# A change to a kernel

A Trainium2 kernel in raw Bass. Each change is traced through the code before it is run; then its result is given, and at the end why.

## The inputs

From the reference program:

~~~python
D_MODEL = 1024
BATCH = 1
SEQ = 1024
DEPTH = 1
MEM_LEN = 256
CONV_CH = D_MODEL // 4
CONV_K = 3
DIFF_HEADS = 4
DIFF_QK_DIM = D_MODEL // 16
DIFF_V_DIM = 2 * DIFF_QK_DIM
MEM_HEADS = 4
MEM_HEAD_DIM = D_MODEL // 16
DIFF_QK_TOTAL = DIFF_HEADS * 2 * DIFF_QK_DIM
DIFF_V_TOTAL = DIFF_HEADS * DIFF_V_DIM
MEM_TOTAL = MEM_HEADS * MEM_HEAD_DIM
IN_WIDTH = 3 * CONV_CH + 2 * DIFF_QK_TOTAL + DIFF_V_TOTAL + MEM_TOTAL
MIX_WIDTH = CONV_CH + DIFF_V_TOTAL + MEM_TOTAL
IN_SPLITS = (CONV_CH, 2 * CONV_CH, 3 * CONV_CH,
             3 * CONV_CH + DIFF_QK_TOTAL,
             3 * CONV_CH + 2 * DIFF_QK_TOTAL,
             3 * CONV_CH + 2 * DIFF_QK_TOTAL + DIFF_V_TOTAL)
N_BUCKETS = 32
MAX_DISTANCE = 128
Q_BLOCK = 128
N_EXPERTS = 32
TOP_K = 4
D_EXPERT = D_MODEL
SWIGLU_ALPHA = 1.702
SWIGLU_LIMIT = 7.0
EXPERT_BLOCK = 128
EPS = 1e-5
NEG = -1e30
kernel_name = "hymba_conv_diffattn_mem_moe_block"
_drawn_inputs = setup_inputs
def setup_inputs(seed: int = 0) -> dict:
    key = jax.random.key(seed)
    ks = jax.random.split(key, 20)
    f32 = jnp.float32
    L, D = DEPTH, D_MODEL
    nrm = lambda k, shape, s: jax.random.normal(k, shape, f32) * s
    gain = lambda k, shape: 1.0 + 0.01 * jax.random.normal(k, shape, f32)
    return {
        "x": jax.random.normal(ks[0], (BATCH, SEQ, D), f32),
        "mem": jax.random.normal(ks[1], (BATCH, MEM_LEN, D), f32),
        "rel_bias": nrm(ks[2], (N_BUCKETS, DIFF_HEADS), 0.5),
        "attn_norm_g": gain(ks[3], (L, D)),
        "w_mix_in": nrm(ks[4], (L, D, IN_WIDTH), D ** -0.5),
        "conv_w": nrm(ks[5], (L, CONV_K, CONV_CH), CONV_K ** -0.5),
        "lambda_qk": nrm(ks[6], (L, 4, DIFF_QK_DIM), 0.1),
        "diff_subln_g": gain(ks[7], (L, DIFF_V_DIM)),
        "mem_norm_g": gain(ks[8], (L, D)),
        "w_mem_kv": nrm(ks[9], (L, D, 2 * MEM_TOTAL), D ** -0.5),
        "w_mix_out": nrm(ks[10], (L, MIX_WIDTH, D), MIX_WIDTH ** -0.5),
        "ffn_norm_g": gain(ks[11], (L, D)),
        "router_w": nrm(ks[12], (L, D, N_EXPERTS), D ** -0.5),
        "router_b": nrm(ks[13], (L, N_EXPERTS), 0.01),
        "w_gate_up": nrm(ks[14], (L, N_EXPERTS, D, 2 * D_EXPERT), D ** -0.5),
        "b_gate_up": nrm(ks[15], (L, N_EXPERTS, 2 * D_EXPERT), 0.01),
        "w_down": nrm(ks[16], (L, N_EXPERTS, D_EXPERT, D), D_EXPERT ** -0.5),
        "b_down": nrm(ks[17], (L, N_EXPERTS, D), 0.01),
        "final_norm_g": gain(ks[18], (D,)),
    }
def setup_inputs(seed=0):
    import zlib
    import numpy as np
    out = dict(_drawn_inputs(seed))
    spreads = {}
    factors = {'diff_subln_g': 19.639,
     'mem_norm_g': 23.475,
     'b_gate_up': 34.859,
     'b_down': 118.953,
     'final_norm_g': 193.134,
     'ffn_norm_g': 5.739,
     'router_b': 19.197}
    for name, (base, spread) in spreads.items():
        noise = np.random.default_rng([zlib.crc32(name.encode()), seed]).standard_normal(out[name].shape)
        drawn = base * np.exp(spread * noise) if base else spread * noise
        out[name] = __import__('jax').numpy.asarray(drawn.astype(out[name].dtype))
    for name, factor in factors.items():
        out[name] = (out[name] * factor).astype(out[name].dtype)
    return out
~~~

## The kernel

This version passes the check below. Parts that the changes do not touch are left out, as marked.

~~~python
import math
from contextlib import ExitStack
import numpy as np
import concourse.bass as bass
from concourse import mybir
f32 = mybir.dt.float32
f32r = mybir.dt.float32r
bf16 = mybir.dt.bfloat16
i32 = mybir.dt.int32
u32 = mybir.dt.uint32
ALU = mybir.AluOpType
ACT = mybir.ActivationFunctionType
AX = mybir.AxisListType
P = 128
D = 1024
S = 1024
KD = D // P
NT = S // P
HALF = 512
# ... lines 20 to 23 left out
UW = 256
EXPERTS = 32
TOPK = 4
# ... lines 27 to 31 left out
ALPHA = 1.702
LIMIT = 7.0
SCALE = QK ** -0.5
SLOTS = 12
PHASE1_SLOTS = 4
CAP = 256
# ... lines 38 to 40 left out
HI_SLOTS = 4
LEAD = 3
UNITS = (("g", 0, 0), ("g", 0, 1), ("u", 0, 0), ("u", 0, 1), ("g", 1, 0), ("g", 1, 1), ("u", 1, 0), ("u", 1, 1),
         ("d", 0, 0), ("d", 1, 0), ("d", 0, 1), ("d", 1, 1))
SHORT = P // 2
LIST = EXPERTS * S
LIST_PAD = P
ROWS = S + P
# ... lines 49 to 57 left out
def hymba_kernel(nc, a, out):
    ctx = ExitStack()
    with ctx:
        def sb(name, shape, dt=f32):
            return ctx.enter_context(nc.sbuf_tensor(name, shape, dt))
        def sem(name):
            return ctx.enter_context(nc.semaphore(name))
# ... lines 65 to 67 left out
        acc_d = nc.dram_tensor("residual_rows", (ROWS, D), f32, kind="Internal").ap()
        list_d = nc.dram_tensor("expert_lists", (LIST + LIST_PAD, 2), f32, kind="Internal").ap()
        with ExitStack() as early_ctx:
            def early_sb(name, shape):
                return early_ctx.enter_context(nc.sbuf_tensor(name, shape, f32r))
# ... lines 73 to 77 left out
            mem_r = early_sb("mem_there", [P, 3072])
            w_hi_r = early_sb("w_hi", [P, 2, KD * UW])
        ring = sb("weight_ring", [P, SLOTS, KD * UW])
        mixT = sb("mixT_hT", [P, KD, S])
        r_v = sb("region_v", [P, 4096])
        r_bias = sb("region_bias", [P, 4096])
        r_mem = sb("region_mem", [P, 3072])
        work = sb("work", [P, 6144])
        def final_tile(t):
            return ring[:, t // 2, D * (t % 2):D * (t % 2) + D]
        def slot(s):
            return ring[:, s, :].rearrange("p (k c) -> p k c", k=KD)
        def home(u):
            return (u + PHASE1_SLOTS) % SLOTS
        def arrived(u, it):
            before = 4 if home(u) < PHASE1_SLOTS else 0
            return it * 16 + 16 * (before + 1)
# ... lines 95 to 118 left out
        kmT = r_mem[:, 2048:2560].rearrange("p (c t) -> p c t", t=MEM)
        vm = r_mem[:, 2560:3072].rearrange("p (m n) -> p m n", m=2)
        wk = work[:, :].rearrange("p (s n) -> p s n", n=1024)
        xg = work[:, 0:BLOCKS * D].rearrange("p (b n) -> p b n", b=BLOCKS)
# ... lines 123 to 133 stand in the diff
        def w_low_part(u):
            at = home(u)
            if at < PHASE1_SLOTS:
                return w_lo_r[:, at, :]
# ... lines 138 to 141 left out
        ident = sb("ident", [P, P])
# ... lines 143 to 149 left out
        lam_in = r_mem[:, 0:4 * QK]
        lam = sb("lam", [P, 8])
        sub_g = sb("sub_g", [P, VD])
# ... lines 153 to 160 stand in the diff
        eps = sb("eps", [P, 1])
        limits = sb("limits", [P, 2])
        ssq = sb("ssq", [P, 10])
# ... lines 164 to 184 left out
        top_e = sb("top_e", [P, NT, TOPK])
# ... lines 186 to 191 left out
        iota_e = sb("iota_e", [P, EXPERTS])
        iota_ei = sb("iota_ei", [P, EXPERTS], i32)
        place = sb("place", [P, EXPERTS])
        dest_j = sb("dest_j", [P, TOPK, EXPERTS])
        dest_f = sb("dest_f", [P, NT, TOPK])
        dest_i = sb("dest_i", [P, NT, TOPK], i32)
        pay = sb("pay", [P, NT, TOPK, 2])
# ... lines 199 to 204 left out
        table_f = sb("table_f", [64, 3])
        table = sb("table", [3, 64], i32)
# ... lines 207 to 210 left out
        ps = ctx.enter_context(nc.psum_tensor("ps", [P, 8, 512], f32))
        names = (
# ... lines 213 to 215 left out
            "ms_done", "ms_max", "ms_exp", "ms_prob", "ms_turned", "ms_t_act", "ms_t_dve", "ms_av", "ms_out",
            "ds_done", "ds_read", "ds_exp", "ds_diff", "ds_turned", "ds_t_act", "ds_av", "ds_out", "ds_sq", "o_std_made",
            "e_y", "e_oT", "e_high", "e_split", "e_mix", "e_x2", "e_x2_sq", "e_xn", "e_hT", "e_hT_act", "e_hT_dve",
# ... lines 219 to 225 stand in the diff
        s = {n: sem(n) for n in names}
        s_x = [sem(f"x_in{n}") for n in range(10)]
# ... lines 228 to 233 stand in the diff
        s_final = [sem(f"final_in{n}") for n in range(NT)]
        s_fout = sem("final_out")
        s_gf = sem("final_gain_in")
        s_fsq = sem("final_std")
        s_fdone = sem("final_done")
# ... lines 239 to 255 left out
        def group_dest(g):
# ... lines 257 to 269 left out
            to, first = (qT, 3) if u < 5 else (kT, 5)
            return to[:, 2 * (u - first) + x, HALF * half:HALF * half + HALF]
        def group_source(g):
            bank = ps[:, g % 8, :]
# ... lines 274 to 313 left out
        def _(sp):
# ... lines 315 to 349 left out
            sp.dma_start(line_d[:, 0:S], line).then_inc(s["line_out"], 16)
            sp.wait_ge(s["consts_made"], 1)
            sp.dma_start(line_d[:, S:LINE], line_neg[:, :]).then_inc(s["line_out"], 16)
# ... lines 353 to 355 left out
            sp.dma_start(rows_d, bass.AP(line_d.tensor, P - 1, [[LINE, HEADS], [-1, P], [1, S]])).then_inc(s["rows_out"], 16)
# ... lines 357 to 365 left out
            def unit_source(e, u):
                side, c, half = UNITS[u]
                col = HALF * c + (D if side == "u" else 0)
                w = w_dn if side == "d" else w_gu
                return w[:, bass.ds(e, 1), 4 * half:4 * half + 4, col:col + HALF].rearrange("p e k n -> p (e k) n")
# ... lines 371 to 380 stand in the diff
            sp.wait_ge(s["ds_av"], NT * HEADS)
            sp.dma_start(ffn_g, a["ffn_norm_g"][0].partition_broadcast(P)).then_inc(s["gain_in"], 16)
            early = [u for u in range(SLOTS) if home(u) in (4, 5, 6, 7, 8, 9)]
            for i in range(NT + 1):
# ... lines 385 to 393 left out
                if i >= 1:
                    j = i - 1
                    sp.wait_ge(s["e_x2"], 2 * i)
                    sp.dma_start(acc_d[P * j:P * j + P, :], wk[:, j % 2, :]).then_inc(s["x2_out"], 16)
                    sp.wait_ge(s["e_xn"], i)
                    sp.dma_start(h_d[P * j:P * j + P, :], wk[:, 2 + j % 2, :]).then_inc(s[f"xn_out{j % 2}"], 16)
            sp.wait_ge(s["e_mix"], 2 * NT)
            sp.wait_ge(s["e_oT"], NT)
            load_biases()
            for u in range(SLOTS):
# ... lines 404 to 409 stand in the diff
            with sp.Fori(0, MAX_ITEMS // GROUP) as group:
                size_group = sp.value_load(table[2:3, bass.ds(group * GROUP + 2, 1)], min_val=0, max_val=CAP + 1)
                with sp.If(size_group > 0):
                    with sp.Fori(0, GROUP) as place_in:
                        k = group * GROUP + place_in
                        here = sp.value_load(table[2:3, bass.ds(k + 2, 1)], min_val=0, max_val=CAP + 1)
                        with sp.If(here > 0):
                            e = sp.value_load(table[0:1, bass.ds(k + 2, 1)], min_val=0, max_val=EXPERTS - 1)
                            for u in range(SLOTS):
                                sp.wait_ge(s["w_used"], k * 12 + (HI_SLOTS + u + 1))
                                sp.dma_start(unit_slot(u), unit_source(e, u)).then_inc(s_w[home(u)], 16)
            sp.wait_ge(s["all_added"], 1)
            for t in range(NT):
                sp.dma_start(final_tile(t), acc_d[P * t:P * t + P, :]).then_inc(s_final[t], 16)
                if t == 0:
                    sp.dma_start(wk[:, 5, :], a["final_norm_g"].partition_broadcast(P)).then_inc(s_gf, 16)
            for t in range(NT):
                sp.wait_ge(s_fdone, t + 1)
                sp.dma_start(out[0, P * t:P * t + P, :], final_tile(t)).then_inc(s_fout, 16)
            sp.wait_ge(s_fout, 16 * NT)
        @block.gpsimd
        def _(pool):
# ... lines 432 to 465 left out
            for i in range(NT):
# ... lines 467 to 469 left out
                for c in range(TOPK):
                    pool.indirect_dma_start(
                        list_d[:, :], bass.IndirectOffsetOnAxis(ap=dest_i[:, i, c:c + 1], axis=0),
                        pay[:, i, c, :], None).then_inc(s["listed"], 16)
            pool.wait_ge(s["listed"], 16 * NT * TOPK)
            pool.wait_ge(s["xn_out0"], 16 * NT // 2)
# ... lines 476 to 480 left out
            def gather(b, kind="full"):
                rows = rows_of(kind)
                pool.indirect_dma_start(
                    xg[rows, b, :], None, h_d[:, :],
                    bass.IndirectOffsetOnAxis(ap=idx_far.bitcast(i32)[rows, b, 0:1], axis=0)).then_inc(s_gather[b], 16)
            def scatter(b, kind="full"):
                rows = rows_of(kind)
                pool.indirect_dma_start(
                    acc_d[:, :], bass.IndirectOffsetOnAxis(ap=idx_now.bitcast(i32)[rows, b, 0:1], axis=0),
                    y_rows[rows, b, :], None, compute_op=ALU.add).then_inc(s_scatter[b], 16)
            load_list(slice(0, CAP))
            pool.wait_ge(s["idx_in"], 16)
# ... lines 493 to 498 stand in the diff
            pool.wait_ge(s["idx_moved"], 1)
            first = pool.value_load(table[1:2, 2:3], min_val=0, max_val=LIST + LIST_PAD - CAP)
            load_list(bass.ds(first, CAP))
# ... lines 502 to 506 left out
            for b in range(BLOCKS):
                pool.wait_ge(s_gather[b], 32)
# ... lines 509 to 514 stand in the diff
                    with pool.Fori(0, GROUP) as place_in:
                        it = group * GROUP + place_in
                        size_now = pool.value_load(table[2:3, bass.ds(it + 1, 1)], min_val=0, max_val=CAP + 1)
                        size_next = pool.value_load(table[2:3, bass.ds(it + 2, 1)], min_val=0, max_val=CAP + 1)
                        size_far = pool.value_load(table[2:3, bass.ds(it + 3, 1)], min_val=0, max_val=CAP + 1)
                        with pool.If(size_now > 0):
                            with pool.If(size_far > 0):
# ... lines 522 to 527 left out
                                by_second(pool, size_far, lambda kind: gather(1, kind),
                                          lambda: pool.dma_start(nothing[0:1, 0, :], ident[0:1, 0:16]).then_inc(s_gather[1], 16))
# ... lines 530 to 533 left out
                            by_second(pool, size_now, lambda kind: scatter(1, kind),
                                      lambda: pool.dma_start(nothing[0:1, 1, :], ident[0:1, 0:16]).then_inc(s_scatter[1], 16))
# ... lines 536 to 539 left out
                            with pool.If(size_next > 0):
# ... lines 541 to 545 left out
                                with pool.If(size_far > 0):
# ... lines 547 to 551 left out
                                    first = pool.value_load(table[1:2, bass.ds(it + 4, 1)], min_val=0,
# ... lines 553 to 560 left out
        def _(pe):
            def mm(o, l, r, first, last):
                return pe.matmul(o, l, r, start=first, stop=last)
# ... lines 564 to 566 left out
            def turn_tile(t, ks):
                for k in ks:
                    ins = pe.transpose(ps[:, h_bank(t // 4, k), P * (t % 4):P * (t % 4) + P], x_tile(t)[:, P * k:P * k + P], ident[:, :])
# ... lines 570 to 663 left out
            NU = NT * HEADS
# ... lines 665 to 708 left out
            def mix_quarter(i, q):
# ... lines 710 to 712 left out
                to = ps[:, 2 * (i % 2) + q // 2, UW * (q % 2):UW * (q % 2) + UW]
# ... lines 714 to 720 left out
            for i in range(NT + 1):
# ... lines 722 to 748 left out
                if i < NT:
                    mix_quarter(i, 3).then_inc(s["e_mix"], 1)
                if i >= 1:
# ... lines 752 to 754 left out
                    for b in range(j + 1):
                        last = mm(rank_place, (tri if b == j else ones_b)[:, :], chosen_b[:, b, :], b == 0, b == j)
                    last.then_inc(s["e_rank"], 1)
            pe.wait_ge(s["e_rank_read"], NT)
# ... lines 759 to 766 stand in the diff
                    for k in range(4):
                        last = pe.transpose(ps[:, bank + half, P * k:P * k + P],
                                            xg[:, b, HALF * half + P * k:HALF * half + P * k + P], ident[:, :])
# ... lines 770 to 775 left out
            def use_unit(it, u, kinds):
                side, c, half = UNITS[u]
                high = w_high_part(u).rearrange("p (k n) -> p k n", k=4)
# ... lines 779 to 783 left out
                elif u == 0:
                    for b in range(len(kinds)):
                        pe.wait_ge(s_xlow[b], it + 1)
                    pe.wait_ge(s["picked"], it + 1)
                for b, kind in enumerate(kinds):
                    bank = ps[:, out_bank(side, c, b, kinds), :]
                    if half == 0:
# ... lines 791 to 794 left out
                                pe.wait_ge(s["silu_made"] if c == 0 else s["up_read"], it * 2 + 3)
                        else:
# ... lines 797 to 810 stand in the diff
                last.then_inc(s["w_used"], 1)
            def item(it, size_next, kinds):
# ... lines 813 to 833 left out
                    pe.sem_inc(s_xturned[1], 1)
                for u in range(10, SLOTS):
# ... lines 836 to 843 stand in the diff
                size_group = pe.value_load(table[2:3, bass.ds(group * GROUP + 1, 1)], min_val=0, max_val=CAP + 1)
                with pe.If(size_group > 0):
# ... lines 846 to 853 left out
        def _(act):
            def high_part(u):
                act.wait_ge(s_w[u % PHASE1_SLOTS], 16 * (u // PHASE1_SLOTS + 1))
# ... lines 857 to 910 left out
            NU = NT * HEADS
# ... lines 912 to 919 left out
            for j in range(NU + 3):
# ... lines 921 to 940 left out
                if NU - 16 <= j < NU:
                    q, part = divmod(j - (NU - 16), 4)
                    cols = slice(HALF * part, HALF * part + HALF)
                    act.wait_ge(s_w[q], 16 * 4)
                    act.activation(w_out_hi(q)[:, cols], ring[:, q, cols], ACT.Copy).then_inc(s["wo_high"], 1)
# ... lines 946 to 949 left out
            def mix_high(i):
                if i >= 2:
                    act.wait_ge(s["e_mix"], 2 * (i - 1))
                high, _ = mix_parts(i)
                act.activation(high[:, 0:2, :], conv_b[:, :, P * i:P * i + P], ACT.Copy)
# ... lines 955 to 960 stand in the diff
                act.wait_ge(s["e_x2"], 2 * j + 2)
                act.activation(wk[:, 4, :], wk[:, j % 2, :], ACT.Square, accum_out=e_ssq[:, j:j + 1]).then_inc(s["act_chain"], 1)
                act.wait_ge(s["act_chain"], 10 + j + 1)
                act.activation(e_std[:, j:j + 1], e_ssq[:, j:j + 1], ACT.Sqrt, scale=1.0 / D, bias=eps[:, :]).then_inc(s["e_x2_sq"], 1)
                if j + 2 < NT:
                    mix_high(j + 2)
                act.wait_ge(s["e_hT"], j + 1)
# ... lines 968 to 973 stand in the diff
                    act.preload_act_table(ACT.Sqrt)
            act.preload_act_table(ACT.Sigmoid)
            act.wait_ge(s["limits_made"], 2)
            def high_unit(it, u):
                act.wait_ge(s_w[home(u)], arrived(u, it))
# ... lines 979 to 985 stand in the diff
                cols = rows_of(kind)
                for half in range(2):
                    ins = act.activation(x_split[:, 4 * half:4 * half + 4, b, 0, cols],
                                         ps[:, bank + half, :].rearrange("p (k t) -> p k t", t=P)[:, :, cols], ACT.Copy)
                ins.then_inc(s_xhigh[b], 1)
            def gate_rest(it, c, kinds):
                if "short" in kinds:
                    b = kinds.index("short")
                    act.wait_ge(s["w_used"], it * 12 + (HI_SLOTS + 4 * c + 2))
                    act.wait_ge(s["a_made"], it * 2 + (c + 1))
                    act.activation(gate_b[0:SHORT, b, :], ps[SHORT:P, out_bank("g", c, b, kinds), :], ACT.Copy).then_inc(s["rest_made"], 1)
            def up_rest(it, c, kinds):
                if "short" in kinds:
                    b = kinds.index("short")
                    act.wait_ge(s["w_used"], it * 12 + (HI_SLOTS + 4 * c + 4))
                    act.wait_ge(s["a_turned"], it * 2 + (c + 1))
                    act.activation(up_b[0:SHORT, b, :], ps[SHORT:P, out_bank("u", c, b, kinds), :], ACT.Copy).then_inc(s["rest_made"], 1)
            def sigmoids(it, c, kinds):
                act.wait_ge(s["w_used"], it * 12 + (HI_SLOTS + 4 * c + 2))
                act.wait_ge(s["a_made"], it * 2 + (c + 1))
                for b, kind in enumerate(kinds):
# ... lines 1007 to 1009 left out
                    ins = act.activation(sig_b[rows, b, :], gate_b[rows, b, :] if kind == "short" else ps[:, out_bank("g", c, b, kinds), :],
# ... lines 1011 to 1013 left out
                for b, kind in enumerate(kinds):
                    rows = rows_of(kind)
                    ins = act.activation(sig_b[rows, b, :], sig_b[rows, b, :], ACT.Sigmoid, scale=-ALPHA, bias=limits[rows, 1:2])
                ins.then_inc(s["sig_made"], 1)
            def a_high(it, c, kinds):
                act.wait_ge(s["a_turned"], it * 2 + (c + 2))
                for b, kind in enumerate(kinds):
                    cols = rows_of(kind)
                    ins = act.activation(a_split[:, 4 * c:4 * c + 4, b, 0, cols],
                                         ps[:, turn_bank(c, b), :].rearrange("p (k t) -> p k t", t=P)[:, :, cols], ACT.Copy)
                ins.then_inc(s["a_high"], 1)
            def results(it, c, kinds):
# ... lines 1026 to 1030 left out
                cols = slice(HALF * c, HALF * c + HALF)
                for b, kind in enumerate(kinds):
                    if kind == "full":
                        ins = act.activation(y_rows[:, b, cols], ps[:, out_bank("d", c, b, kinds), :], ACT.Copy, scale=idx_now[:, b, 1:2])
                    else:
                        ins = act.activation(y_rows[0:SHORT, b, cols], ps[SHORT:P, out_bank("d", c, b, kinds), :], ACT.Copy)
                ins.then_inc(s["rest_made"] if "short" in kinds else s["y_made"], 1)
            def item(it, size_next, kinds):
# ... lines 1039 to 1052 left out
                with act.If(size_next > 0):
                    x_high(0, it + 1, "full")
                high_unit(it, 10)
                high_unit(it, 11)
                a_high(it, 1, kinds)
# ... lines 1058 to 1064 stand in the diff
                    high_unit(it + 1, 2)
                for c in range(2):
                    results(it, c, kinds)
# ... lines 1068 to 1082 stand in the diff
            by_second(act, size_first, lambda kind: x_high(1, 0, kind, 2), lambda: act.sem_inc(s_xhigh[1], 1))
            with act.Fori(0, MAX_ITEMS // GROUP) as group:
                size_group = act.value_load(table[2:3, bass.ds(group * GROUP + 1, 1)], min_val=0, max_val=CAP + 1)
# ... lines 1086 to 1093 left out
            for t in range(NT):
                act.wait_ge(s_final[t], 16)
                act.activation(wk[:, 4, :], final_tile(t), ACT.Square, accum_out=e_ssq[:, t:t + 1]).then_inc(s["act_chain"], 1)
                act.wait_ge(s["act_chain"], 18 + t + 1)
                act.activation(e_std[:, t:t + 1], e_ssq[:, t:t + 1], ACT.Sqrt, scale=1.0 / D, bias=eps[:, :]).then_inc(s_fsq, 1)
        @block.vector
        def _(dve):
            chain = [0]
            def link(ins):
                chain[0] += 1
                ins.then_inc(s["dve_chain"], 1)
                dve.wait_ge(s["dve_chain"], chain[0])
# ... lines 1106 to 1112 left out
            for t in range(10):
# ... lines 1114 to 1116 left out
                if t in (3, 7):
                    half = t // 4
                    low_part(half)
                    cols = slice(HALF * half, HALF * half + HALF)
# ... lines 1121 to 1187 left out
            NU = NT * HEADS
# ... lines 1189 to 1211 left out
            for j in range(NU + 1):
# ... lines 1213 to 1217 left out
                if NU - 15 <= j <= NU:
                    q, part = divmod(j - (NU - 15), 4)
                    cols = slice(HALF * part, HALF * part + HALF)
# ... lines 1221 to 1227 left out
            def norm_heads(i):
# ... lines 1229 to 1232 left out
                dve.tensor_tensor(ov, ov, sub_g[:, :].unsqueeze(1).broadcast_to((P, HEADS, VD)), ALU.mult).then_inc(s["e_y"], 1)
# ... lines 1234 to 1237 left out
            def mix_low(i):
                dve.wait_ge(s["e_high"], i + 1)
                high, low = mix_parts(i)
                high = high.bitcast(f32)
                dve.tensor_tensor(low[:, 2:6, :], ps[:, 4, :].rearrange("p (h t) -> p h t", h=HEADS), high[:, 2:6, :], ALU.subtract)
                dve.tensor_tensor(low[:, 0:2, :], conv_b[:, :, P * i:P * i + P], high[:, 0:2, :], ALU.subtract)
                dve.tensor_tensor(low[:, 6:8, :], mixT[:, 6:8, P * i:P * i + P], high[:, 6:8, :], ALU.subtract).then_inc(s["e_split"], 1)
            norm_heads(0)
            mix_low(0)
            norm_heads(1)
# ... lines 1248 to 1258 stand in the diff
                dve.tensor_tensor(x_half, ps[:, 2 * (i % 2) + half, :], x_half, ALU.add).then_inc(s["e_x2"], 1)
            def choose(j):
                dve.wait_ge(s["e_log"], j + 1)
                dve.tensor_tensor(logits[:, :], ps[:, 7, 0:EXPERTS], router_b[:, :], ALU.add).then_inc(s["e_log_read"], 1)
# ... lines 1263 to 1268 left out
                for c in range(1, TOPK):
                    to = chosen_b[:, j, :] if c == TOPK - 1 else chosen[:, :]
                    ins = dve.scalar_tensor_tensor(out=to, in0=iota_e[:, :], scalar=top_e[:, j, c:c + 1], in1=chosen[:, :],
# ... lines 1272 to 1274 left out
                    else:
                        ins.then_inc(s["e_chosen"], 1)
# ... lines 1277 to 1279 left out
            def destinations(j):
                ranks_read(j)
                link(dve.scalar_tensor_tensor(out=place[:, :], in0=iota_e[:, :], scalar=float(S), in1=place[:, :], op0=ALU.mult, op1=ALU.add))
                for c in range(TOPK):
                    ins = dve.scalar_tensor_tensor(out=dest_j[:, c, :], in0=iota_e[:, :], scalar=top_e[:, j, c:c + 1], in1=place[:, :],
                                                   op0=ALU.is_equal, op1=ALU.mult)
# ... lines 1286 to 1291 stand in the diff
                    add_mixed(j, 1)
                if i >= 2:
                    destinations(j - 1)
                if i >= 1:
# ... lines 1296 to 1302 left out
                    dve.wait_ge(s["e_x2"], 2 * j + 2)
                    dve.scalar_tensor_tensor(out=wk[:, 2 + j % 2, :], in0=wk[:, j % 2, :], scalar=e_rstd[:, j:j + 1], in1=ffn_g,
                                             op0=ALU.mult, op1=ALU.mult).then_inc(s["e_xn"], 1)
# ... lines 1306 to 1312 left out
                if i >= 1:
                    dve.wait_ge(s["e_hT"], j + 1)
# ... lines 1315 to 1323 stand in the diff
            link(dve.tensor_copy(cnt, e0))
            link(dve.tensor_scalar(nch, cnt, float(CAP), 1.0, ALU.is_gt, ALU.add))
            for n in range(2, S // CAP):
# ... lines 1327 to 1345 left out
            link(dve.tensor_tensor(table_f[:, 0:1], t1[:, 0:1], t1[:, 5:6], ALU.mult))
            link(dve.scalar_tensor_tensor(out=t1[:, 6:7], in0=t1[:, 0:1], scalar=float(S), in1=t1[:, 6:7], op0=ALU.mult, op1=ALU.add))
            link(dve.tensor_tensor(table_f[:, 1:2], t1[:, 6:7], t1[:, 5:6], ALU.mult))
# ... lines 1349 to 1355 stand in the diff
                dve.tensor_tensor(w_low_part(u), ring[:, home(u), :], w_high_part(u).bitcast(f32), ALU.subtract)\
                    .then_inc(s["w_low_made"], 1)
            def low_place(part, kind):
                return part[:, :, 1, :] if kind == "full" else part[:, :, 0, SHORT:P]
            def x_low(b, it, kind, bank=6):
                dve.wait_ge(s_xhigh[b], it + 1)
                cols = rows_of(kind)
                for half in range(2):
                    ks = slice(4 * half, 4 * half + 4)
                    ins = dve.tensor_tensor(low_place(x_split[:, ks, b], kind),
                                            ps[:, bank + half, :].rearrange("p (k t) -> p k t", t=P)[:, :, cols],
                                            x_split[:, ks, b, 0, cols].bitcast(f32), ALU.subtract)
                ins.then_inc(s_xlow[b], 1)
            def a_low(it, c, kinds):
                dve.wait_ge(s["a_high"], it * 2 + (c + 1))
                ks = slice(4 * c, 4 * c + 4)
                for b, kind in enumerate(kinds):
                    cols = rows_of(kind)
                    ins = dve.tensor_tensor(low_place(a_split[:, ks, b], kind),
# ... lines 1375 to 1384 left out
            def products(it, c, kinds):
                dve.wait_ge(s["sig_made"], it * 2 + (c + 1))
                for b, kind in enumerate(kinds):
                    rows = rows_of(kind)
                    ins = dve.scalar_tensor_tensor(out=sig_b[rows, b, :], scalar=LIMIT, in1=sig_b[rows, b, :], op0=ALU.min, op1=ALU.mult,
# ... lines 1390 to 1396 left out
                for b, kind in enumerate(kinds):
# ... lines 1398 to 1400 left out
                    ins = dve.tensor_scalar(place, ps[:, out_bank("u", c, b, kinds), :] if kind == "full" else place, LIMIT, -LIMIT,
# ... lines 1402 to 1405 left out
                for b, kind in enumerate(kinds):
                    rows = rows_of(kind)
                    ins = dve.scalar_tensor_tensor(out=up_b[rows, b, :], in0=up_b[rows, b, :], scalar=1.0, in1=sig_b[rows, b, :],
# ... lines 1409 to 1417 left out
            def item(it, size_next, kinds):
# ... lines 1419 to 1444 left out
                if "short" not in kinds:
                    dve.sem_inc(s["sum_made"], 6)
# ... lines 1447 to 1461 stand in the diff
                    with dve.Fori(0, GROUP) as place_in:
                        it = group * GROUP + place_in
                        size_now = dve.value_load(table[2:3, bass.ds(it + 1, 1)], min_val=0, max_val=CAP + 1)
# ... lines 1465 to 1469 left out
            for t in range(NT):
                dve.wait_ge(s_fsq, t + 1)
                link(dve.reciprocal(e_rstd[:, t:t + 1], e_std[:, t:t + 1]))
                dve.scalar_tensor_tensor(out=final_tile(t), in0=final_tile(t), scalar=e_rstd[:, t:t + 1], in1=wk[:, 5, :],
                                         op0=ALU.mult, op1=ALU.mult).then_inc(s_fdone, 1)
# ... lines 1475 to 1491 left out
~~~

## The check

Each version is built for the chip and then run in the instruction-level simulator with its race detector on. The run must end, and the outputs must be finite and agree with the reference within bounds. A version can fail by a data race, a semaphore race, a deadlock, NaN or inf, wrong values, a read of memory that it has not written, or a refusal by the build. The simulator fills memory that was never written with NaN and refuses most reads of bytes that still belong to an earlier tile.

## Change 1, to the kernel above

~~~diff
--- before.py
+++ after.py
@@ -123,11 +123,12 @@
         y_rows = work[:, 2048:2048 + BLOCKS * D].rearrange("p (b n) -> p b n", b=BLOCKS)
         gate_b = work[:, 4096:5120].rearrange("p (b n) -> p b n", b=BLOCKS)
         up_b = work[:, 5120:6144].rearrange("p (b n) -> p b n", b=BLOCKS)
-        bias_at = ((0, 2 * D), (2 * EXPERTS, D))
-        bias_again = r_bias[:, D:3 * D]
-        def bias_part(region, at, part, n=1):
-            row, cols = bias_at[at]
-            return region[row + part * EXPERTS:row + (part + n) * EXPERTS, 0:cols]
+        first_rows, rest_rows, third_rows, last_rows = (slice(n * EXPERTS, n * EXPERTS + EXPERTS) for n in range(4))
+        side_cols, down_cols = slice(0, 2 * D), slice(2 * D, 3 * D)
+        side_again, down_again = r_bias[rest_rows, D:3 * D], r_bias[rest_rows, 0:D]
+        gatesT = w_hi_r[:, 1, 0:S]
+        def bias_pair(t):
+            return (2, 4, 0)[t % 3]
         sig_b = r_mem[:, 2048:3072].rearrange("p (b n) -> p b n", b=BLOCKS)
         def w_high_part(u):
             return hT_hi[:, 2 * (u % HI_SLOTS):2 * (u % HI_SLOTS) + 2, :].rearrange("p k t -> p (k t)")
@@ -153,8 +154,9 @@
         rel = sb("rel", [BUCKETS, HEADS])
         router_w = sb("router_w", [P, KD, EXPERTS])
         router_b = sb("router_b", [P, EXPERTS])
-        pick = ctx.enter_context(nc.sbuf_tensor("pick", [P, 2, EXPERTS], f32r))
-        picked = ctx.enter_context(nc.sbuf_tensor("picked", [P, 2, P + SHORT], f32r))
+        pick = ctx.enter_context(nc.sbuf_tensor("pick", [P, EXPERTS], f32r))
+        picked = ctx.enter_context(nc.sbuf_tensor("picked", [P, P + SHORT], f32r))
+        gates_all = sb("gates_all", [P, NT, EXPERTS])
         line = wk[0:HEADS, 5, :]
         line_neg = sb("line_neg", [HEADS, P])
         one_hot = r_mem[0:BUCKETS, S:2 * S]
@@ -219,7 +221,8 @@
             "e_log", "e_log_read", "e_chosen", "e_exp", "e_rank", "e_rank_read", "e_dest", "x2_out", "xn_out0",
             "listed", "lam_exp", "pool_waited", "xn_out1", "tab_f", "tab_ps", "tab_made",
             "gain_in", "idx_in", "idx_moved", "idx_kept", "all_added", "pick_made",
-            "bias_in", "bias_high", "bias_low", "picked",
+            "bias_in", "bias_blank", "bias_high", "bias_low", "picked",
+            "gates_made", "gates_turned", "gates_high", "gates_low", "down_made", "down_read",
             "w_high_made", "w_low_made", "limits_made", "below_made", "rest_made", "sum_made", "w_used", "up_read", "sig_made", "silu_made", "a_made",
             "a_turned", "a_high", "a_low", "y_made", "pe_item", "act_item", "dve_item",
         )
@@ -228,6 +231,7 @@
         s_w = [sem(f"w_in{n}") for n in range(SLOTS)]
         s_gather = [sem(f"gathered{b}") for b in range(BLOCKS)]
         s_scatter = [sem(f"scattered{b}") for b in range(BLOCKS)]
+        s_down = [sem(f"down_added{n}") for n in range(NT // 2)]
         s_xturned = [sem(f"x_turned{b}") for b in range(BLOCKS)]
         s_xhigh = [sem(f"x_high{b}") for b in range(BLOCKS)]
         s_xlow = [sem(f"x_low{b}") for b in range(BLOCKS)]
@@ -371,10 +375,10 @@
             def unit_slot(u):
                 return ring[:, home(u), :].rearrange("p (k n) -> p k n", k=4)
             def load_biases():
-                for at, name in enumerate(("b_gate_up", "b_down")):
-                    sp.dma_start(bias_part(r_mem, at, 0), a[name][0]).then_inc(s["bias_in"], 16)
-                    sp.dma_start(bias_part(r_mem, at, 1), a[name][0]).then_inc(s["bias_in"], 16)
-                    sp.dma_start(bias_part(bias_again, at, 1), a[name][0]).then_inc(s["bias_in"], 16)
+                for to in (r_mem[first_rows, down_cols], r_mem[rest_rows, down_cols], r_mem[third_rows, down_cols], down_again):
+                    sp.dma_start(to, a["b_down"][0]).then_inc(s["bias_in"], 16)
+                for to in (r_mem[first_rows, side_cols], r_mem[rest_rows, side_cols], side_again):
+                    sp.dma_start(to, a["b_gate_up"][0]).then_inc(s["bias_in"], 16)
             def load_first(u):
                 sp.dma_start(unit_slot(u), unit_source(0, u)).then_inc(s_w[home(u)], 16)
             sp.wait_ge(s["ds_diff"], NT * HEADS)
@@ -404,6 +408,8 @@
                 if u == 8:
                     for b in range(BLOCKS):
                         sp.wait_ge(s_gather[b], 16)
+                if u >= 8:
+                    sp.wait_ge(s_down[home(u)], 32)
                 if u not in early:
                     load_first(u)
             sp.wait_ge(s["tab_made"], 1)
@@ -493,6 +499,11 @@
             for b in range(BLOCKS):
                 gather(b)
             pool.tensor_copy(idx_now[:, :, :], idx_far[:, :, :]).then_inc(s["idx_moved"], 1)
+            for t in range(NT):
+                pool.wait_ge(s["down_read"], t + 1)
+                pool.indirect_dma_start(
+                    acc_d[:, :], bass.IndirectOffsetOnAxis(ap=pay.bitcast(i32)[:, t, 0, 0:1], axis=0),
+                    final_tile(t), None, compute_op=ALU.add).then_inc(s_down[t // 2], 16)
             pool.wait_ge(s["tab_made"], 1)
             for b in range(BLOCKS):
                 pool.wait_ge(s_gather[b], 16)
@@ -509,6 +520,8 @@
             pool.wait_ge(s["idx_kept"], 1)
             first = pool.value_load(table[1:2, 3:4], min_val=0, max_val=LIST + LIST_PAD - CAP)
             load_list(bass.ds(first, CAP))
+            for n in range(NT // 2):
+                pool.wait_ge(s_down[n], 32)
             with pool.Fori(0, MAX_ITEMS // GROUP) as group:
                 size_group = pool.value_load(table[2:3, bass.ds(group * GROUP + 1, 1)], min_val=0, max_val=CAP + 1)
                 with pool.If(size_group > 0):
@@ -759,8 +772,24 @@
             for b in range(NT):
                 last = mm(rank_place, ones_b[:, :], chosen_b[:, b, :], b == 0, b == NT - 1)
             last.then_inc(s["e_rank"], 1)
-            pe.wait_ge(s["tab_f"], 1)
-            pe.transpose(ps[0:3, 4, 0:64], table_f[:, :], ident[0:64, 0:64]).then_inc(s["tab_ps"], 1)
+            pe.wait_ge(s["e_x2"], 2 * NT)
+            pe.wait_ge(s["gates_made"], NT)
+            for t in range(NT):
+                last = pe.transpose(ps[:, t // 4, P * (t % 4):P * (t % 4) + P],
+                                    gates_all[:, t, :].unsqueeze(1).broadcast_to((P, P // EXPERTS, EXPERTS)), ident[:, :])
+            last.then_inc(s["gates_turned"], 1)
+            pe.wait_ge(s["gates_low"], 1)
+            pe.wait_ge(s["bias_low"], 1)
+            for t in range(NT):
+                if t >= 3:
+                    pe.wait_ge(s["down_read"], t - 2)
+                for c in range(2):
+                    last = mm(ps[:, bias_pair(t) + c, :], gatesT[:, P * t:P * t + P], mem_r[:, 2 * D + HALF * c:2 * D + HALF * c + HALF],
+                              True, True)
+                last.then_inc(s["down_made"], 1)
+                if t == 5:
+                    pe.wait_ge(s["tab_f"], 1)
+                    pe.transpose(ps[0:3, 6, 0:64], table_f[:, :], ident[0:64, 0:64]).then_inc(s["tab_ps"], 1)
             pe.wait_ge(s["tab_made"], 1)
             def turn_x(b, bank=6):
                 for half in range(2):
@@ -797,14 +826,14 @@
                             pe.wait_ge(s["silu_made"] if side == "g" else s["up_read"], it * 2 + (c + 1 if len(kinds) > 1 else 1))
                             if (len(kinds), b, c) in ((2, 1, 0), (1, 0, 1)):
                                 pe.wait_ge(s["y_made"], it * 2 + 1)
-                        which = 1 if side == "d" else 0
-                        row = picked[:, which, 0:P] if kind == "full" else picked[:, which, SHORT:SHORT + P]
-                        at = (D if side == "u" else 0) + HALF * c
-                        mm(bank, row, mem_r[:, at:at + HALF], True, False)
+                        if side != "d":
+                            row = picked[:, 0:P] if kind == "full" else picked[:, SHORT:SHORT + P]
+                            at = (D if side == "u" else 0) + HALF * c
+                            mm(bank, row, mem_r[:, at:at + HALF], True, False)
                     for kk in range(4):
                         k = 4 * half + kk
                         first, second = rows[:, k, b, 0, :], rows[:, k, b, 1, :]
-                        mm(bank, first, high[:, kk, :], False, False)
+                        mm(bank, first, high[:, kk, :], side == "d" and k == 0, False)
                         last = mm(bank, first, low[:, kk, :], False, kind == "short" and k == KD - 1)
                         if kind == "full":
                             last = mm(bank, second, high[:, kk, :], False, k == KD - 1)
@@ -836,8 +865,11 @@
                     use_unit(it, u, kinds)
             for b in range(BLOCKS):
                 pe.wait_ge(s_gather[b], 16)
+                if b == 1:
+                    pe.wait_ge(s["down_read"], 7)
                 turn_x(b, 6 - 4 * b)
             pe.wait_ge(s["bias_low"], 2)
+            pe.wait_ge(s["down_read"], NT)
             pe.sem_inc(s["w_used"], HI_SLOTS)
             pe.sem_inc(s["a_turned"], 1)
             with pe.Fori(0, MAX_ITEMS // GROUP) as group:
@@ -955,6 +987,9 @@
                 act.activation(high[:, 6:8, :], mixT[:, 6:8, P * i:P * i + P], ACT.Copy)
                 act.wait_ge(s["e_oT"], i + 1)
                 act.activation(high[:, 2:6, :], ps[:, 4, :].rearrange("p (h t) -> p h t", h=HEADS), ACT.Copy).then_inc(s["e_high"], 1)
+            def first_high(u):
+                act.wait_ge(s_w[home(u)], arrived(u, 0))
+                act.activation(w_high_part(u), ring[:, home(u), :], ACT.Copy).then_inc(s["w_high_made"], 1)
             for i in range(2):
                 mix_high(i)
             for j in range(NT):
@@ -968,6 +1003,10 @@
                 if j >= 1:
                     act.wait_ge(s["e_log"], j)
                 act.activation(h2T[:, 0:4, :], ps[:, 5, :].rearrange("p (k t) -> p k t", t=P), ACT.Copy).then_inc(s["e_hT_act"], 1)
+                if j == NT - 1:
+                    act.wait_ge(s["e_mix"], 2 * NT)
+                    for u in range(2):
+                        first_high(u)
                 act.wait_ge(s["e_chosen"], j + 1)
                 act.activation(top_exp[:, :], top8[:, 0:TOPK], ACT.Exp, bias=top_neg[:, :], accum_out=top_sum[:, :]).then_inc(s["e_exp"], 1)
                 if j + 1 < NT:
@@ -979,7 +1018,7 @@
                 act.wait_ge(s["w_used"], it * 12 + (u + 1))
                 act.activation(w_high_part(u), ring[:, home(u), :], ACT.Copy).then_inc(s["w_high_made"], 1)
             def pick_expert(e):
-                act.activation(picked[:, :, 0:P], pick[:, :, e].bitcast(f32).broadcast_to((P, 2, P)), ACT.Copy)\
+                act.activation(picked[:, 0:P], pick[:, e].bitcast(f32).broadcast_to((P, P)), ACT.Copy)\
                     .then_inc(s["picked"], 1)
             def x_high(b, it, kind, bank=6):
                 act.wait_ge(s_xturned[b], it + 1)
@@ -1058,7 +1097,7 @@
                 with act.If(size_next > 0):
                     high_unit(it + 1, 0)
                     expert = act.value_load(table[0:1, bass.ds(it + 2, 1)], min_val=0, max_val=EXPERTS - 1)
-                    act.wait_ge(s["w_used"], it * 12 + (HI_SLOTS + 10))
+                    act.wait_ge(s["w_used"], it * 12 + (HI_SLOTS + 7))
                     pick_expert(bass.ds(expert, 1))
                     by_second(act, size_next, lambda kind: x_high(1, it + 1, kind), lambda: act.sem_inc(s_xhigh[1], 1))
                     high_unit(it + 1, 1)
@@ -1068,15 +1107,20 @@
                 if "short" not in kinds:
                     act.sem_inc(s["rest_made"], 6)
             act.sem_inc(s["y_made"], 1)
-            act.wait_ge(s["e_mix"], 2 * NT)
-            for u in range(LEAD):
-                act.wait_ge(s_w[home(u)], arrived(u, 0))
-                act.activation(w_high_part(u), ring[:, home(u), :], ACT.Copy).then_inc(s["w_high_made"], 1)
-            act.wait_ge(s["bias_in"], 16 * 6)
-            for at in range(2):
-                act.activation(bias_part(mem_r, at, 0, 2), bias_part(r_mem, at, 0, 2), ACT.Copy).then_inc(s["bias_high"], 1)
+            first_high(2)
+            act.wait_ge(s["xn_out0"], 16 * NT // 2)
+            act.wait_ge(s["gates_turned"], 1)
+            act.activation(gatesT.rearrange("p (a n) -> p a n", a=2), ps[:, 0:2, :], ACT.Copy).then_inc(s["gates_high"], 1)
+            act.wait_ge(s["bias_in"], 16 * 7)
+            act.wait_ge(s["bias_blank"], 2)
+            for cols in (down_cols, side_cols):
+                act.activation(mem_r[:, cols], r_mem[:, cols], ACT.Copy).then_inc(s["bias_high"], 1)
             act.wait_ge(s["pick_made"], 1)
             pick_expert(slice(0, 1))
+            for t in range(NT):
+                act.wait_ge(s["down_made"], t + 1)
+                act.activation(final_tile(t).rearrange("p (a n) -> p a n", a=2), ps[:, bias_pair(t):bias_pair(t) + 2, :], ACT.Copy)\
+                    .then_inc(s["down_read"], 1)
             x_high(0, 0, "full")
             act.wait_ge(s["tab_made"], 1)
             size_first = act.value_load(table[2:3, 1:2], min_val=0, max_val=CAP + 1)
@@ -1248,11 +1292,8 @@
             mix_low(1)
             norm_heads(2)
             dve.wait_ge(s["consts_made"], 1)
-            dve.memset(picked[:, :, P:P + SHORT].bitcast(f32), 0.0)
-            for which in range(2):
-                at = 2 * EXPERTS * which
-                ins = dve.tensor_tensor(pick[:, which, :], ident[:, at:at + EXPERTS], ident[:, at + EXPERTS:at + 2 * EXPERTS], ALU.add)
-            ins.then_inc(s["pick_made"], 1)
+            dve.memset(picked[:, P:P + SHORT].bitcast(f32), 0.0)
+            dve.tensor_tensor(pick[:, :], ident[:, 0:EXPERTS], ident[:, EXPERTS:2 * EXPERTS], ALU.add).then_inc(s["pick_made"], 1)
             def add_mixed(i, half):
                 dve.wait_ge(s["e_mix"], 2 * i + half + 1)
                 x_half = wk[:, i % 2, HALF * half:HALF * half + HALF]
@@ -1286,6 +1327,13 @@
                 link(ins)
                 link(dve.reduce_sum(dest_f[:, j, :], dest_j[:, :, :], axis=AX.X))
                 dve.tensor_copy(dest_i[:, j, :], dest_f[:, j, :]).then_inc(s["e_dest"], 1)
+            def gate_rows(j):
+                for c in range(TOPK):
+                    ins = dve.tensor_scalar(dest_j[:, c, :], iota_e[:, :], top_e[:, j, c:c + 1], pay[:, j, c, 1:2], ALU.is_equal, ALU.mult)
+                link(ins)
+                ins = dve.reduce_sum(gates_all[:, j, :], dest_j[:, :, :].rearrange("p c e -> p e c"), axis=AX.X)
+                ins.then_inc(s["gates_made"], 1)
+                dve.wait_ge(s["gates_made"], j + 1)
             for i in range(NT + 1):
                 j = i - 1
                 if i >= 1:
@@ -1315,9 +1363,22 @@
                     if j >= 1:
                         dve.wait_ge(s["e_log"], j)
                     dve.tensor_copy(h2T[:, 4:8, :], ps[:, 6, :].rearrange("p (k t) -> p k t", t=P)).then_inc(s["e_hT_dve"], 1)
+                    if j == NT - 1:
+                        dve.wait_ge(s["e_mix"], 2 * NT)
+                        dve.memset(r_mem[last_rows, down_cols], 0.0).then_inc(s["bias_blank"], 1)
+                        dve.memset(r_mem[2 * EXPERTS:P, side_cols], 0.0).then_inc(s["bias_blank"], 1)
                     choose(j)
+                    if j < NT - 1:
+                        gate_rows(j)
             destinations(NT - 1)
             ranks_read(NT)
+            gate_rows(NT - 1)
+            dve.wait_ge(s["gates_high"], 1)
+            dve.tensor_tensor(gatesT[third_rows, :].rearrange("p (a n) -> p a n", a=2), ps[third_rows, 0:2, :],
+                              gatesT[third_rows, :].bitcast(f32).rearrange("p (a n) -> p a n", a=2), ALU.subtract).then_inc(s["gates_low"], 1)
+            dve.wait_ge(s["bias_high"], 1)
+            dve.tensor_tensor(mem_r[rest_rows, down_cols], down_again, mem_r[rest_rows, down_cols].bitcast(f32), ALU.subtract)\
+                .then_inc(s["bias_low"], 1)
             cnt, nch, end, start, tmp, oh = (t32[:, n, :] for n in range(6))
             e0 = place[0:64, :]
             jj = iota_p[0:64, :]
@@ -1349,7 +1410,7 @@
             dve.scalar_tensor_tensor(out=table_f[:, 2:3], in0=t1[:, 4:5], scalar=1.0, in1=t1[:, 5:6], op0=ALU.add, op1=ALU.mult)\
                 .then_inc(s["tab_f"], 1)
             dve.wait_ge(s["tab_ps"], 1)
-            dve.tensor_copy(table[:, :], ps[0:3, 4, 0:64]).then_inc(s["tab_made"], 1)
+            dve.tensor_copy(table[:, :], ps[0:3, 6, 0:64]).then_inc(s["tab_made"], 1)
             dve.wait_ge(s["tab_made"], 1)
             def low_unit(it, u):
                 dve.wait_ge(s["w_high_made"], it * 12 + (u + 1))
@@ -1447,15 +1508,15 @@
                 dve.sem_inc(s["dve_item"], 1)
             for name in ("silu_made", "up_read", "a_made"):
                 dve.sem_inc(s[name], 1)
-            for u in range(LEAD):
-                low_unit(0, u)
-            for at in range(2):
-                dve.wait_ge(s["bias_high"], at + 1)
-                dve.tensor_tensor(bias_part(mem_r, at, 1), bias_part(bias_again, at, 1), bias_part(mem_r, at, 1).bitcast(f32),
-                                  ALU.subtract).then_inc(s["bias_low"], 1)
+            low_unit(0, 0)
+            dve.wait_ge(s["bias_high"], 2)
+            dve.tensor_tensor(mem_r[rest_rows, side_cols], side_again, mem_r[rest_rows, side_cols].bitcast(f32), ALU.subtract)\
+                .then_inc(s["bias_low"], 1)
             x_low(0, 0, "full")
             size_first = dve.value_load(table[2:3, 1:2], min_val=0, max_val=CAP + 1)
             by_second(dve, size_first, lambda kind: x_low(1, 0, kind, 2), lambda: dve.sem_inc(s_xlow[1], 1))
+            low_unit(0, 1)
+            low_unit(0, 2)
             with dve.Fori(0, MAX_ITEMS // GROUP) as group:
                 size_group = dve.value_load(table[2:3, bass.ds(group * GROUP + 1, 1)], min_val=0, max_val=CAP + 1)
                 with dve.If(size_group > 0):
~~~

### Trace

1. Hunks, in order.
   - Views: `bias_at` goes. In come row and column slices, `side_again`, `down_again` (`r_bias[32:64, 0:D]`, new bytes), `gatesT = w_hi_r[:, 1, 0:S]` and `bias_pair`.
   - `pick` and `picked` lose a dimension; `gates_all` is new.
   - Semaphores: `bias_blank`, `gates_*`, `down_made`, `down_read`, `s_down[4]`.
   - SP: seven bias loads; loads of u>=8 wait on `s_down[home(u)]`.
   - Pool: eight accumulating scatters from `final_tile(t)`; a wait for all before the items.
   - PE: gate transposes (banks 0,1), down-bias products (pairs 2,4,0), table transpose to bank 6; no bias matmul for side d.
   - ACT: `first_high`, `gatesT`, bias rounding, `final_tile` evacuation, earlier pick wait.
   - DVE: blanks, `gate_rows`, low parts, table read from bank 6, `low_unit` reordered.

2. Space. `gates_all` adds 8*32*4 = 1024 B; `pick` drops 128 B and `picked` 768 B. Growth is 128 B per partition. The full total cannot be formed.

3. Arithmetic of the down bias. The transpose input repeats 32 gates four times, so every 32-row group holds gates^T. ACT rounds all rows; DVE turns rows 64:96 into the remainder. `mem_r` down rows are high, low, high, zero. The sum is gh*bh + gh*bl + gl*bh + 0, the usual split. The items scaled down output plus bias by the gate, so moving gate*b_down outside is equal. Values close.

4. Side bias. `pick` has ones at rows e and 32+e only; rows 64:128 of the side columns are memset, so no NaN meets a zero. For a short block `picked[:, 64:192]` is 64 picks and 64 zeros, as before.

5. Does side d start its group? `start` is `side == "d" and k == 0`; half 0, kk 0 gives k=0, while half 1 has k=4..7. The first matmul uses all 128 columns of `first`, so both halves of a short block are started. The Trainium skill says the starting matmul clears bits over the bank and overwrites; this is one start per bank. Closed.

6. Bias counts. SP issues 4+3 = 7 DMAs; ACT waits `16 * 7`. DVE gives `bias_blank` 2. ACT raises `bias_high` to 1 for down and 2 for side; DVE waits 1 then 2; `bias_low` goes 1 then 2. PE waits 1 before the down products and 2 before the items. All match. The memset rows 96:128 (down) and 64:128 (side) are disjoint from the loaded rows.

7. Are the new bias bytes free? `r_mem[:, 2D:3D]` held `vm` and part of `kmT`, finished before mixing ends; later it is `sig_b`, written by ACT only after ACT has waited `down_made` 8. SP reaches `load_biases` after `e_xn` 8, so `ffn_g` is finished wherever it lies. Whether `h2T` lies in the new columns or in `r_bias[:, 0:D]` is in left-out lines; no guess is made.

8. `gatesT` bytes. The early list ends with `mem_there` and `w_hi`, matching `region_mem` and `work`, which puts `gatesT` at `work[:, 2048:3072]`, or `wk[:, 2, :]`. Its last contents are row block j=6, stored under `xn_out0`. Stores for j=0,2,4,6 give 64, and ACT waits `16 * NT // 2` = 64. The PE transpose of j=6 was met through `e_hT`. `y_rows` overwrites it only in the items, after `down_made` 8. Closed.

9. PSUM banks.
   - PE waits `e_x2` 16 before banks 0,1. DVE reads them for `gates_low`, and PE waits that.
   - t=0: 2,3. t=1: 4,5. t=2: 0,1. t=3: 2,3 after `down_read` 1. t=5: 0,1 after 3. t=6: 2,3 after 4. t=7: 4,5 after 5.
   - `turn_x(1, 2)` uses 2,3 after `down_read` 7, which frees t=6. Items wait for 8.
   - Bank 6 gets the table after t=5; `turn_x(0, 6)` follows `tab_made`, so DVE has read it.
   - Last ranks: DVE runs `ranks_read(NT)` before `gate_rows(NT - 1)`, so PE passes `gates_made` 8 only after that read, whichever bank holds the ranks.

   No pair of engines shares a bank unordered.

10. Deadlock? DVE: `gate_rows(7)` → PE transposes → ACT `gates_high` → DVE `gates_low` → bias low → table → `tab_f`. ACT before `gates_high` needs `first_high(2)`, an early load (home 6), and the h stores. SP issues `load_biases` before any `s_down` wait. Pool needs `down_read` 1..8. PE stops at t=5 for `tab_f`, which DVE reaches needing nothing from later PE work. SP's wait on `s_down` holds back units 8..11 and SP's later loads, not wanted by this chain. `first_high(0)` and `(1)` inside j=7 need homes 4,5 and `e_mix` 16; SP's loop needs `e_x2` 16 and `e_xn` 8, produced earlier. No cycle.

11. `final_tile(t)` occupies ring slots 0..3. Old `w_out` is finished by `e_mix` 16. Pool reads tile t after `down_read` t+1. SP overwrites home 0 (u=8) after `s_down[0]` = 32, from t=0,1; home 3 (u=11) after t=6,7. Closed.

12. Scatter into `acc_d`. Offsets are `pay` column 0, the same payload later read back as i32 indices; each t names its own 128 tokens, so no row repeats among the eight. The Trainium skill warns that an accumulating DMA beside another access of the same bytes loses writes; here rows are disjoint, and pool waits all four `s_down` before item scatters. Are the `x2_out` stores finished? The earlier `gather` overwrites `wk` 0 and 1, the source of those stores, so the passing code must already be ordered behind them before the new scatters; the wait itself is in left-out lines.

13. `gate_rows` on DVE. The skill warns that back-to-back operations do not protect a read of a fresh `[P,1]` scalar. `top_e` has been used in `choose`. `pay[:, j, c, 1:2]` is written in left-out lines; whether that write is linked when `gate_rows(j)` follows `choose(j)` at once is not visible. The `dest_j` write is linked and its reduce is waited on through `gates_made`, so reuse is safe.

14. Earlier pick. The last bias matmul is u=6, giving `w_used` it*12+4+7, exactly the wait. The preceding `high_unit(it + 1, 0)` already waits it*12+13. Closed. ACT raises `w_high_made` for 0,1,2 in order, and DVE's delayed low units 1,2 keep the order before the items.

15. Legality. f32r meets f32r in the down matmul; 3-D activation shapes match; SBUF operand quadrants are 32/32. The stride-0 view in `pe.transpose` flattens to 128 columns; the Trainium skill does not state a rule against it, so the builder's handling stays a small risk.

16. Weighing. No printed line shows a fault. The riskiest new access is the scatter from `final_tile(t)` into `acc_d` with ring slots 0..3 reloaded afterwards, closed by `sp.wait_ge(s_down[home(u)], 32)` and pool's wait on all four. Remaining doubt: the `pay` write before `gate_rows`, the placement of `h2T`, and the broadcast transpose. The forecast is a pass.

Verdict before the run: it passes the check (chance of passing: 77 in 100).

### Result

The version was refused by the build.

~~~text
AssertionError: matmul: the stationary operand (lhsT) lowers to [[256, 128], [0, 4], [1, 32]], which must be a [K, M] pattern with exactly one free dimension (got 3 dims including the partition dim); slice or rearrange lhsT so its free dims merge (the compiler back end: "RHS AP can only have one free dimension")
  line 1550, in kernel: hymba_kernel(nc, aps, out)
  line 573, in hymba_kernel: @block.tensor
  line 778, in _: last = pe.transpose(ps[:, t // 4, P * (t % 4):P * (t % 4) + P],
~~~

## Trying a fix

The build refuses the input of `pe.transpose`, which serves as the stationary operand. `gates_all` has rows of 8 * 32 = 256 elements over 128 partitions, hence `[256, 128]`. Change 1 adds `gates_all[:, t, :].unsqueeze(1).broadcast_to(...)`, giving `[0, 4]` for the repeats and `[1, 32]` for the experts. A step of 0 cannot merge with the inner step of 1, so two free dimensions remain; step 15 wrongly flattened them. This repair stores the four copies. `wk[:, 4, :]` holds 8 * 128 columns and is overwritten wholly by each `ACT.Square`, so it is scratch once `e_x2_sq` reaches 8. DVE can fill it after the last `gate_rows`, with no further allocation, and PE must wait for a ninth `gates_made`. No other printed transpose input is broadcast.

~~~diff
--- before.py
+++ after.py
@@ -774,8 +774,8 @@
             last.then_inc(s["e_rank"], 1)
             pe.wait_ge(s["e_x2"], 2 * NT)
-            pe.wait_ge(s["gates_made"], NT)
+            pe.wait_ge(s["gates_made"], NT + 1)
             for t in range(NT):
                 last = pe.transpose(ps[:, t // 4, P * (t % 4):P * (t % 4) + P],
-                                    gates_all[:, t, :].unsqueeze(1).broadcast_to((P, P // EXPERTS, EXPERTS)), ident[:, :])
+                                    wk[:, 4, P * t:P * t + P], ident[:, :])
             last.then_inc(s["gates_turned"], 1)
             pe.wait_ge(s["gates_low"], 1)
@@ -1374,4 +1374,9 @@
             ranks_read(NT)
             gate_rows(NT - 1)
+            dve.wait_ge(s["e_x2_sq"], NT)
+            gate_copies = wk[:, 4, :].rearrange("p (t r e) -> p t r e", t=NT, r=P // EXPERTS)
+            for r in range(P // EXPERTS):
+                ins = dve.tensor_copy(gate_copies[:, :, r, :], gates_all[:, :, :])
+            ins.then_inc(s["gates_made"], 1)
             dve.wait_ge(s["gates_high"], 1)
             dve.tensor_tensor(gatesT[third_rows, :].rearrange("p (a n) -> p a n", a=2), ps[third_rows, 0:2, :],
~~~

Each transpose now reads 128 consecutive columns, one free dimension. The ninth `gates_made` follows all four copies, and `gates_turned` precedes later uses of `gate_b`, so the scratch stays intact. Allocation does not grow and no wait cycle is added. The refusal stopped the build early, so faults behind it may remain: the `pay` write before `gate_rows`, the unprinted place of `h2T`, or another tenant of `wk[:, 4, :]`. A pass is somewhat more likely than not. Chance of passing: 66 in 100.

The patched version passed the check.

The run confirms that the stored copies lift the refusal, and that the build and the race detector accept the whole change; it was not run on a chip. The patch cures the fault and keeps all of the change. It gives up a direct start: PE now waits for four more DVE copies. That no other tenant of `wk[:, 4, :]` came in the way rested partly on left-out lines. No hunk was tested alone.

## Why change 1 failed

The rule comes from the build's message: the stationary operand of a matmul without DoubleRow, and so the input of `pe.transpose`, must have exactly one free dimension after its steps are merged. Before the change, the transposes printed in full took plain slices, such as `table_f[:, :]`, whose free columns form a single run.

On a chip. The build refuses this version, so no program exists and nothing reaches a chip.

The trace in hindsight. Step 15 went wrong. It stated that "The stride-0 view in `pe.transpose` flattens to 128 columns", and left the view as "a small risk". The steps of the view were never written down, and a size of 4*32 = 128 is not a merge. The operand form was new to the visible code and deserved more than a line. Step 3 counted on the same view; its arithmetic holds once the four copies are stored, as in the patched version. Step 16 listed the broadcast transpose as a doubt but did not follow it, and its "No printed line shows a fault" was false, since the refused operand is printed in the diff. Its other two doubts, the `pay` write and the place of `h2T`, raised no failure in the patched version. Step 7 also has a slip without effect on the result: `kmT` is `r_mem[:, 2048:2560]`, so all of it, not part, lies in `r_mem[:, 2D:3D]`.

To carry over. When a change feeds a broadcast or rearranged view to a matmul without DoubleRow or a transpose as its stationary operand, write out its step and count pairs and check that the free dimensions merge into one; a step of 0 above a unit-step run does not.
